# A change to a kernel

A Trainium2 kernel in Tile. Each change is traced through the code before it is run; then its result is given, and at the end why.

## The inputs

From the reference program:

~~~python
D_MODEL = 1024
BATCH = 1
SEQ = 512
DEPTH = 1
ATT_HEADS = 16
ATT_HEAD_DIM = 64
KV_LATENT = 128
IDX_HEADS = 8
IDX_DIM = 64
TOPK_MAX = 256
Q_BLOCK = 128
REL_BUCKETS = 32
REL_MAX_DIST = 128
SSM_INNER = 2 * D_MODEL
SSM_HEAD_DIM = 64
SSM_HEADS = SSM_INNER // SSM_HEAD_DIM
SSM_GROUPS = 4
SSM_HEADS_PER_GROUP = SSM_HEADS // SSM_GROUPS
SSM_STATE = 128
SSM_CONV = 4
SSM_CHUNK = 128
SSM_XBC = SSM_INNER + 2 * SSM_GROUPS * SSM_STATE
FFN_DIM = 2816
FFN_CONV = 3
EPS = 1e-6
IN_SPLITS = (
    ATT_HEADS * ATT_HEAD_DIM,
    KV_LATENT,
    IDX_HEADS * IDX_DIM,
    IDX_DIM,
    IDX_HEADS,
    SSM_INNER,
    SSM_XBC,
    SSM_HEADS,
    D_MODEL,
    D_MODEL,
)
IN_COLS = sum(IN_SPLITS)
kernel_name = "hybrid_dsa_ssd_convffn_block"
_drawn_inputs = setup_inputs
def setup_inputs(seed: int = 0) -> dict:
    key = jax.random.key(seed)
    ks = jax.random.split(key, 24)
    f32 = jnp.float32
    def nrm(k, shape, scale):
        return jax.random.normal(k, shape, f32) * scale
    def gain(k, shape):
        return 1.0 + 0.05 * jax.random.normal(k, shape, f32)
    dt0 = jnp.exp(jax.random.uniform(ks[8], (DEPTH, SSM_HEADS), f32,
                                     math.log(1e-3), math.log(1e-1)))
    dt_bias = dt0 + jnp.log(-jnp.expm1(-dt0))
    return {
        "x": nrm(ks[0], (BATCH, SEQ, D_MODEL), 1.0),
        "rel_bias": nrm(ks[1], (REL_BUCKETS, ATT_HEADS), 0.5),
        "norm_mix": gain(ks[2], (DEPTH, D_MODEL)),
        "w_in": nrm(ks[3], (DEPTH, D_MODEL, IN_COLS), D_MODEL ** -0.5),
        "kv_norm": gain(ks[4], (DEPTH, KV_LATENT)),
        "w_uk": nrm(ks[5], (DEPTH, ATT_HEADS, ATT_HEAD_DIM, KV_LATENT), ATT_HEAD_DIM ** -0.5),
        "w_uv": nrm(ks[6], (DEPTH, ATT_HEADS, ATT_HEAD_DIM, KV_LATENT), KV_LATENT ** -0.5),
        "conv_ssm_w": nrm(ks[7], (DEPTH, SSM_CONV, SSM_XBC), SSM_CONV ** -0.5),
        "conv_ssm_b": nrm(ks[9], (DEPTH, SSM_XBC), 0.01),
        "dt_bias": dt_bias,
        "a_log": jnp.log(jax.random.uniform(ks[10], (DEPTH, SSM_HEADS), f32, 1.0, 16.0)),
        "d_skip": 1.0 + 0.1 * jax.random.normal(ks[11], (DEPTH, SSM_HEADS), f32),
        "ssm_norm": gain(ks[12], (DEPTH, SSM_INNER)),
        "w_att_out": nrm(ks[13], (DEPTH, ATT_HEADS * ATT_HEAD_DIM, D_MODEL),
                         (ATT_HEADS * ATT_HEAD_DIM) ** -0.5),
        "w_ssm_out": nrm(ks[14], (DEPTH, SSM_INNER, D_MODEL), SSM_INNER ** -0.5),
        "w_out": nrm(ks[15], (DEPTH, D_MODEL, D_MODEL), D_MODEL ** -0.5),
        "norm_ffn": gain(ks[16], (DEPTH, D_MODEL)),
        "w_ffn_up": nrm(ks[17], (DEPTH, D_MODEL, 2 * FFN_DIM), D_MODEL ** -0.5),
        "conv_ffn_w": nrm(ks[18], (DEPTH, FFN_CONV, 2 * FFN_DIM), FFN_CONV ** -0.5),
        "conv_ffn_b": nrm(ks[19], (DEPTH, 2 * FFN_DIM), 0.01),
        "w_ffn_down": nrm(ks[20], (DEPTH, FFN_DIM, D_MODEL), FFN_DIM ** -0.5),
        "norm_final": gain(ks[21], (D_MODEL,)),
    }
def setup_inputs(seed=0):
    import zlib
    import numpy as np
    out = dict(_drawn_inputs(seed))
    spreads = {}
    factors = {'kv_norm': 4.736,
     'conv_ssm_b': 7.456,
     'conv_ffn_b': 8.0,
     'd_skip': 3.111,
     'ssm_norm': 4.827,
     'norm_ffn': 3.183}
    for name, (base, spread) in spreads.items():
        noise = np.random.default_rng([zlib.crc32(name.encode()), seed]).standard_normal(out[name].shape)
        drawn = base * np.exp(spread * noise) if base else spread * noise
        out[name] = __import__('jax').numpy.asarray(drawn.astype(out[name].dtype))
    for name, factor in factors.items():
        out[name] = (out[name] * factor).astype(out[name].dtype)
    return out
~~~

## The kernel

This version passes the check below. Parts that the changes do not touch are left out, as marked.

~~~python
import math
from contextlib import ExitStack
import numpy as np
import concourse.bass as bass
import concourse.tile as tile
from concourse import mybir
F32 = mybir.dt.float32
R32 = mybir.dt.float32r
AF = mybir.ActivationFunctionType
OP = mybir.AluOpType
P = 128
S = 512
NB = S // P
D = 1024
KD = D // P
H = 16
HI = 8
G = 4
HG = 8
NF = 22
EPS = 1e-6
NEG = -1e30
BUCKETS = 32
MAXDIST = 128
UW = 383
SEG = (0, 128, 512, 896)
SEGW = 1408
_P = {}
# ... lines 29 to 33 left out
NPRM = _off
_C = {}
# ... lines 36 to 39 left out
NCST = _off
NKEEP = 384
def _body(ctx, tc, x, prm_d, cst_d, nfin_d, wI_d, wX_d, wSO_d, wQ_d, wG_d, wAO_d, wO_d, wUp_d, wDn_d,
          wkv_d, out):
    nc = tc.nc
    enter = ctx.enter_context
    PS = bass.MemoryType.PSUM
    const = enter(tc.tile_pool(name="const", bufs=1))
    big = enter(tc.tile_pool(name="big", bufs=1))
    wp = enter(tc.tile_pool(name="wp", bufs=3))
    dram = enter(tc.tile_pool(name="dram", bufs=1, space=bass.MemoryType.DRAM))
    pm = enter(tc.tile_pool(name="pm", bufs=4, space=PS))
    pc = enter(tc.tile_pool(name="pc", bufs=4, space=PS))
    def mmt(name):
        return pm.tile([P, 512], F32, tag="mm", name=name)
    def cht(name):
        return pc.tile([P, 512], F32, tag="ch", name=name)
    def f(t):
        return t.bitcast(F32)
    prm = const.tile([P, NPRM], F32, tag="prm", name="prm")
    cst = const.tile([P, NKEEP], F32, tag="cst", name="cst")
    def pv(n, a=0, b=None):
        o, w = _P[n]
        return prm[:, o + a:o + (w if b is None else b)]
    def cv(n):
        o, w = _C[n]
        return cst[:, o:o + w]
    ident = cv("ident")
    def split(hi, lo, src, lo_eng=None):
        nc.scalar.activation(hi, src, AF.Copy)
        (lo_eng or nc.vector).tensor_tensor(lo, src, f(hi), OP.subtract)
    wcnt = [0]
    def weight(src, w=1024):
        i = wcnt[0]
        wcnt[0] += 1
        raw = wp.tile([P, w], F32, tag="wr", name=f"wr{i}", bufs=2)
        nc.sync.dma_start(raw, src)
        hi = wp.tile([P, w], R32, tag="wh", name=f"wh{i}", bufs=3)
        lo = wp.tile([P, w], R32, tag="wl", name=f"wl{i}", bufs=3)
        split(hi, lo, raw, lo_eng=nc.gpsimd)
        return hi, lo
    def mm3(ps, terms):
        seq = [(a[0], b[0]) for a, b in terms] + [(a[0], b[1]) for a, b in terms] + [(a[1], b[0]) for a, b in terms]
        for i, (l, r) in enumerate(seq):
            nc.tensor.matmul(ps, l, r, start=(i == 0), stop=(i == len(seq) - 1))
    def rsqrt(dst, ss, scale, eps, n, pool):
        t = pool.tile([P, n], F32, tag="rsq", name="rsq")
        nc.vector.tensor_scalar(t, ss, scale, eps, OP.mult, OP.add)
        nc.gpsimd.tensor_tensor(dst, t, mhalf[:, :n], OP.pow)
    mhalf = const.tile([P, 8], F32, tag="mhalf", name="mhalf")
    nc.vector.memset(mhalf, -0.5)
    actT = [(big.tile([P, S], R32, tag=f"ah{k}", name=f"hTh{k}"), big.tile([P, S], R32, tag=f"al{k}", name=f"hTl{k}"))
            for k in range(KD)]
    def norm_T(xts, gname, dst, pool, sq, scl):
        for hf in range(2):
            alloc = mmt if hf == 0 else cht
            ps = [alloc(f"nT{gname}{hf}{i}").rearrange("p (k n) -> p k n", k=2) for i in range(KD // 2)]
            for bb in range(2):
                b = 2 * hf + bb
                xn = pool.tile([P, D], F32, tag="xn", name=f"xn{gname}{b}", bufs=4)
                ss = pool.tile([P, 1], F32, tag="nss", name=f"nss{gname}{b}", bufs=4)
                rs = pool.tile([P, 1], F32, tag="nrs", name=f"nrs{gname}{b}", bufs=4)
                if sq[b] == "v":
                    nc.vector.scalar_tensor_tensor(xn, xts[b], 1.0, xts[b], OP.mult, OP.mult, accum_out=ss)
                else:
                    nc.scalar.activation(xn, xts[b], AF.Square, accum_out=ss)
                rsqrt(rs, ss, 1.0 / D, EPS, 1, pool)
                if scl[b] == "a":
                    nc.scalar.activation(xn, xts[b], AF.Copy, scale=rs)
                else:
                    nc.vector.tensor_scalar(xn, xts[b], rs, None, OP.mult)
                for k in range(KD):
                    nc.tensor.transpose(ps[k // 2][:, k % 2, bb * P:(bb + 1) * P], xn[:, k * P:(k + 1) * P], ident)
            hs = slice(hf * 256, (hf + 1) * 256)
            for k in range(KD):
                g = pv(gname, k, k + 1)
                p_ = ps[k // 2][:, k % 2, :]
                nc.scalar.activation(dst[k][0][:, hs], p_, AF.Copy, scale=g)
                nc.vector.scalar_tensor_tensor(dst[k][1][:, hs], p_, g, f(dst[k][0][:, hs]), OP.mult, OP.subtract)
    def proj_half(ps, w, hf):
        hs = slice(hf * 256, (hf + 1) * 256)
        mm3(ps[:, hs], [((w[0][:, k * P:(k + 1) * P], w[1][:, k * P:(k + 1) * P]),
                         (actT[k][0][:, hs], actT[k][1][:, hs])) for k in range(KD)])
    def proj_T(ps, w):
        mm3(ps, [((w[0][:, k * P:(k + 1) * P], w[1][:, k * P:(k + 1) * P]), actT[k]) for k in range(KD)])
    mid_stack = ExitStack()
    mid = mid_stack.enter_context(tc.tile_pool(name="mid", bufs=1, side="right"))
    ckvT = (mid.tile([P, S], R32, tag="ckh", name="ckh"), mid.tile([P, S], R32, tag="ckl", name="ckl"))
    widx = const.tile([P, NB, HI], F32, tag="widx", name="widx")
    msk = mid.tile([P, SEGW], F32, tag="msk", name="msk")
    acD = dram.tile([P, P], F32, tag="acD", name="acD")
    uD = dram.tile([H, UW], F32, tag="uD", name="uD")
    skD = dram.tile([H, P, UW], F32, tag="skD", name="skD")
    ys2 = [big.tile([P, 2, S], F32, tag=f"ys{k}", name=f"ys{k}") for k in range(KD // 2)]
    yssm = [ys2[k // 2][:, k % 2, :] for k in range(KD)]
    yps = ExitStack()
    yp = yps.enter_context(tc.tile_pool(name="yp", bufs=1, side="right"))
    dtS = yp.tile([P, NB, 32], F32, tag="dtS", name="dtS")
    acS = yp.tile([P, NB, 32], F32, tag="acS", name="acS")
    expaq = yp.tile([P, NB, 32], F32, tag="expaq", name="expaq")
    dst8 = yp.tile([P, NB, 32], F32, tag="dst8", name="dst8")
    cdec = yp.tile([P, NB, 32], F32, tag="cdec", name="cdec")
    with tc.tile_pool(name="n1", bufs=2) as n1:
        cs1 = n1.tile([P, NCST - NKEEP], F32, tag="cs1", name="cs1", bufs=1)
        tri, ones, oh = cs1[:, 0:128], cs1[:, 128:256], cs1[:BUCKETS, 256:256 + UW]
        xts = [n1.tile([P, D], F32, tag="x", name=f"x{b}", bufs=4) for b in range(NB)]
        def load_x(b):
            nc.sync.dma_start(xts[b], x[b * P:(b + 1) * P, :])
        load_x(0)
        nc.sync.dma_start(cst, cst_d[:, :NKEEP])
        load_x(1)
        w0 = weight(wI_d[0])
        load_x(2)
        load_x(3)
        w1 = weight(wI_d[1])
        nc.sync.dma_start(prm, prm_d)
        nc.sync.dma_start(cs1, cst_d[:, NKEEP:])
        norm_T(xts, "gmix", actT, n1, "vava", "aavv")
        ps = mmt("pkidx")
        psc = mmt("pcr")
        for hf in range(2):
            proj_half(ps, w0, hf)
            proj_half(psc, w1, hf)
        KI = yp.tile([P, S], R32, tag="yTh0", name="KI")
        kl = n1.tile([P, S], R32, tag="kl", name="kIl", bufs=1)
        nc.scalar.activation(KI[0:64], ps[0:64], AF.Copy)
        nc.vector.tensor_tensor(kl[0:64], ps[0:64], f(KI[0:64]), OP.subtract)
        nc.sync.dma_start(f(KI[64:128]), f(kl[0:64]))
        sw = n1.tile([P, S], F32, tag="sw", name="sw", bufs=1)
        nc.scalar.activation(sw[64:104], ps[64:104], AF.Copy)
        pw = cht("pw")[:, :NB * 40].rearrange("p (a b) -> p a b", a=NB)
        for b in range(NB):
            nc.tensor.transpose(pw[:, b, :], sw[64:104, b * P:(b + 1) * P], ident[64:104, 64:104])
        nc.vector.tensor_copy(widx, pw[:, :, 0:8])
        nc.vector.tensor_tensor(dtS, pw[:, :, 8:40], pv("dtb").unsqueeze(1).to_broadcast([P, NB, 32]), OP.add)
        crT = n1.tile([P, S], F32, tag="crT", name="crT", bufs=1)
        nc.vector.tensor_copy(crT, psc)
        def latent():
            ckv = n1.tile([P, NB, 128], F32, tag="ckv", name="ckv", bufs=1)
            css = n1.tile([P, NB], F32, tag="css", name="css", bufs=1)
            crs = n1.tile([P, NB], F32, tag="crs", name="crs", bufs=1)
            junk = n1.tile([P, 128], F32, tag="junk", name="junk", bufs=1)
            pcs = cht("pcs").rearrange("p (a b) -> p a b", a=NB)
            for b in range(NB):
                nc.tensor.transpose(pcs[:, b, :], crT[:, b * P:(b + 1) * P], ident)
            for b in range(NB):
                nc.scalar.activation(junk, pcs[:, b, :], AF.Square, accum_out=css[:, b:b + 1])
            rsqrt(crs, css, 1.0 / 128, EPS, 4, n1)
            for b in range(NB):
                nc.vector.scalar_tensor_tensor(ckv[:, b, :], pcs[:, b, :], crs[:, b:b + 1], pv("kvg"), OP.mult, OP.mult)
            pk = cht("pckv")
            for b in range(NB):
                nc.tensor.transpose(pk[:, b * P:(b + 1) * P], ckv[:, b, :], ident)
            nc.scalar.activation(ckvT[0], pk, AF.Copy)
            nc.vector.tensor_tensor(ckvT[1], pk, f(ckvT[0]), OP.subtract)
        dx = dtS.rearrange("p a b -> p (a b)")
        e = n1.tile([P, 128], F32, tag="sp_e", name="sp_e", bufs=1)
        z = n1.tile([P, 128], F32, tag="sp_z", name="sp_z", bufs=1)
        z2 = n1.tile([P, 128], F32, tag="sp_z2", name="sp_z2", bufs=1)
        pl = n1.tile([P, 128], F32, tag="sp_p", name="sp_p", bufs=1)
        nc.vector.scalar_tensor_tensor(e, dx, -1.0, dx, OP.mult, OP.max)
        nc.scalar.activation(e, e, AF.Exp, scale=-1.0)
# ... lines 202 to 209 left out
        nc.vector.tensor_scalar(dx, dx, 0.0, None, OP.max)
        nc.vector.scalar_tensor_tensor(dx, pl, 2.0, dx, OP.mult, OP.add)
        av = n1.tile([P, 32], F32, tag="av", name="av", bufs=1)
        nc.scalar.activation(av, pv("alog"), AF.Exp)
        adt = n1.tile([P, NB, 32], F32, tag="adt", name="adt", bufs=1)
        nc.vector.scalar_tensor_tensor(adt, dtS, -1.0, av.unsqueeze(1).to_broadcast([P, NB, 32]), OP.mult, OP.mult)
        adf = adt.rearrange("p a b -> p (a b)")
        pa = cht("pac")
# ... lines 218 to 220 left out
        acT = n1.tile([P, 128], F32, tag="acT", name="acT", bufs=1)
        nc.vector.tensor_copy(acT, pa[:, 128:256])
        nc.sync.dma_start(acD, acT)
        acf = acS.rearrange("p a b -> p (a b)")
        nc.vector.tensor_copy(acf, pa[:, 0:128])
        d8 = dst8.rearrange("p a b -> p (a b)")
# ... lines 227 to 235 left out
        us = n1.tile([H, UW], F32, tag="us", name="us", bufs=1)
# ... lines 237 to 240 left out
    sd = sds.enter_context(tc.tile_pool(name="sd", bufs=2))
    def dup_q(ps, name, tags, pool, scale, bufs):
        out = []
        for hh in range(2):
            r, o = slice(64 * hh, 64 * hh + 64), slice(64 - 64 * hh, 128 - 64 * hh)
            hi = pool.tile([P, S], R32, tag=tags[2 * hh], name=f"{name}h{hh}", bufs=bufs)
            lo = pool.tile([P, S], R32, tag=tags[2 * hh + 1], name=f"{name}l{hh}", bufs=bufs)
            nc.scalar.activation(hi[r], ps[r], AF.Copy, scale=scale)
            nc.vector.scalar_tensor_tensor(lo[r], ps[r], scale, f(hi[r]), OP.mult, OP.subtract)
            nc.sync.dma_start(f(hi[o]), f(hi[r]))
            nc.sync.dma_start(f(lo[o]), f(lo[r]))
            out.append((hi, lo))
        return out
    sc = [msk[:, SEG[i]:SEG[i] + (i + 1) * P] for i in range(NB)]
    for t in range(4):
        qw = weight(wI_d[2 + t])
        ps = mmt(f"pqidx{t}")
        proj_T(ps, qw)
        qI = dup_q(ps, f"qI{t}", ("xv0", "xv1", "Ch", "Cl"), sd, 1.0, 2)
        for hh in range(2):
            h = 2 * t + hh
            for i in range(1, NB):
                n = (i + 1) * P
                pl_ = cht(f"pix{h}_{i}")[:, :n]
                nc.tensor.matmul(pl_, qI[hh][0][:, i * P:(i + 1) * P], KI[:, :n], start=True, stop=False)
                nc.tensor.matmul(pl_, qI[hh][1][:, i * P:(i + 1) * P], KI[:, :n], start=False, stop=True)
                rl = sd.tile([P, S], F32, tag="dec", name=f"rl{h}_{i}", bufs=4)
                nc.scalar.activation(rl[:, :n], pl_, AF.Relu)
# ... lines 269 to 273 left out
    def topk_steps():
        out = []
        for i in range(1, NB):
            n = (i + 1) * P
            m8 = const.tile([P, 8], F32, tag="m8", name=f"m8_{i}", bufs=2)
            def rnd(i=i, n=n, m8=m8, k=0):
                if k == 0:
                    nc.vector.tensor_tensor(sc[i][:, n - P:], sc[i][:, n - P:], cv("maskc"), OP.add)
                nc.vector.max(m8, sc[i])
                nc.vector.match_replace(sc[i], m8, sc[i], -3e38)
                if k == 15:
                    nc.vector.tensor_scalar(sc[i], sc[i], -2e38, NEG, OP.is_lt, OP.mult)
                    nc.vector.tensor_scalar(sc[i], sc[i], NEG, -1.0, OP.subtract, OP.mult)
            out += [lambda r=rnd, k=k: r(k=k) for k in range(16)]
        return out
    def weave(chain, fill):
        total = sum(w for w, _ in chain) or 1
        acc = done = 0
        for w, step in chain:
            step()
            acc += w
            want = int(len(fill) * acc / total + 1e-6)
            for k in range(done, want):
                fill[k]()
            done = want
        for k in range(done, len(fill)):
            fill[k]()
    def proj_steps(name, wsrc, after, parts=2):
        st = {}
        def seq():
            wh, wl = st["w"]
            for a, b in ((wh, 0), (wh, 1), (wl, 0)):
                for k in range(KD):
                    yield a[:, k * P:(k + 1) * P], actT[k][b]
        def part(j):
            def run():
                if j == 0:
                    st["w"] = weight(wsrc)
                    st["ps"] = mmt(name)
                    st["it"] = list(seq())
                for i in range(24 * j // parts, 24 * (j + 1) // parts):
                    nc.tensor.matmul(st["ps"], *st["it"][i], start=(i == 0), stop=(i == 23))
                if j == parts - 1:
                    after(st["ps"])
            return run
        return [part(j) for j in range(parts)]
    def xbc_fill(g, X):
        def conv(j):
            def after(ps):
                ti = 6 * g + j
                u = sd.tile([P, S], F32, tag="u", name=f"u{ti}", bufs=2)
# ... lines 325 to 329 left out
                if j < 4:
                    v = sd.tile([P, S], F32, tag=f"xv{j}", name=f"xv{ti}", bufs=(2, 2, 1, 1)[j])
# ... lines 332 to 336 left out
                hi = sd.tile([P, S], R32, tag=nm + "h", name=f"{nm}h{g}", bufs=1 + (nm == "C"))
                lo = sd.tile([P, S], R32, tag=nm + "l", name=f"{nm}l{g}", bufs=1 + (nm == "C"))
# ... lines 339 to 343 left out
        def btrans():
            pb = cht(f"pB{g}")
            for c in range(NB):
                nc.tensor.transpose(pb[:, c * P:(c + 1) * P], X["Bu"][:, c * P:(c + 1) * P], ident)
            BS = (sd.tile([P, S], R32, tag="BSh", name=f"BSh{g}"), sd.tile([P, S], R32, tag="BSl", name=f"BSl{g}"))
            nc.scalar.activation(BS[0], pb, AF.Copy)
            nc.vector.tensor_tensor(BS[1], pb, f(BS[0]), OP.subtract)
            X["BS"] = BS
# ... lines 352 to 359 left out
    def z_fill(g, Z):
        st = {}
        def step(q4, b2):
            def run():
# ... lines 364 to 368 left out
                for b in (2 * b2, 2 * b2 + 1):
# ... lines 370 to 377 left out
                    if q4 == 3:
                        t = sd.tile([P, S], F32, tag=f"zs{b}", name=f"zs{g}_{b}", bufs=1)
# ... lines 380 to 383 left out
    def so_fill(g, yT, parts=1):
        st = {}
        def step(d, j):
            def run():
                if d % 2 == 0 and j == 0:
                    st["w"] = weight(wSO_d[4 * g + d // 2])
                if j == 0:
                    st["ps"] = mmt(f"pso{g}_{d}")
                wh, wl = st["w"]
                ps = st["ps"]
                sl = [slice(j * 256 + (d % 2) * P, j * 256 + (d % 2) * P + P) for j in range(4)]
                seq = [(a[:, sl[j]], yT[j][b]) for a, b in ((wh, 0), (wh, 1), (wl, 0)) for j in range(4)]
                for i in range(12 * j // parts, 12 * (j + 1) // parts):
                    nc.tensor.matmul(ps, *seq[i], start=(i == 0), stop=(i == 11))
                if j < parts - 1:
                    return
                if g == 0:
                    nc.scalar.activation(yssm[d], ps, AF.Copy)
                else:
                    nc.vector.tensor_tensor(yssm[d], yssm[d], ps, OP.add)
            return run
        return [step(d, j) for d in range(KD) for j in range(parts)]
    def ssd_chain(g, X, Z, uss):
        hs = slice(g * HG, (g + 1) * HG)
        st = {"M": {}, "X2": {}, "y": {}, "xw": {}}
        def bc(t, n, r=HG):
            return t.unsqueeze(2).to_broadcast([P, r, n])
        def prep_cb():
            B, C = X["B"], X["C"]
            pcb = cht(f"pcb{g}")
            for c in range(NB):
                cs = slice(c * P, (c + 1) * P)
                mm3(pcb[:, cs], [((B[0][:, cs], B[1][:, cs]), (C[0][:, cs], C[1][:, cs]))])
            cb = sd.tile([P, NB, P], F32, tag="cb", name=f"cb{g}", bufs=1)
            nc.vector.tensor_tensor(cb, pcb.rearrange("p (a b) -> p a b", a=NB),
                                    cv("cbm").unsqueeze(1).to_broadcast([P, NB, P]), OP.mult)
            st["cb"] = cb
        def prep_x(c):
            cs = slice(c * P, (c + 1) * P)
            px = cht(f"px{g}_{c}")
            for j in range(4):
                nc.tensor.transpose(px[:, j * P:(j + 1) * P], X[j][:, cs], ident)
            px3 = px.rearrange("p (r q) -> p r q", r=HG)
            xdt = sd.tile([P, HG, 64], F32, tag="xdt", name=f"xdt{g}_{c}", bufs=1)
            nc.vector.tensor_tensor(xdt, px3, bc(dtS[:, c, hs], 64), OP.mult)
            y = sd.tile([P, HG, 64], F32, tag="y", name=f"y{g}_{c}", bufs=4)
            nc.vector.tensor_tensor(y, px3, bc(pv("dsk")[:, hs], 64), OP.mult)
            st["y"][c] = y
            for half in range(2):
                X2 = sd.tile([P, 4, 2, 64], R32, tag="X2", name=f"X2{g}_{c}_{half}", bufs=4)
                xh = xdt[:, 4 * half:4 * half + 4, :]
                nc.scalar.activation(X2[:, :, 0, :], xh, AF.Copy)
                nc.vector.tensor_tensor(X2[:, :, 1, :], xh, f(X2[:, :, 0, :]), OP.subtract)
                st["X2"][c, half] = X2
            if c < NB - 1:
                xwh = sd.tile([P, S], R32, tag="xwh", name=f"xwh{g}_{c}", bufs=1)
                xwl = sd.tile([P, S], R32, tag="xwl", name=f"xwl{g}_{c}", bufs=1)
                nc.vector.tensor_tensor(xdt, xdt, bc(dst8[:, c, hs], 64), OP.mult)
                split(xwh, xwl, xdt.rearrange("p r q -> p (r q)"), lo_eng=nc.vector)
                st["xw"][c] = (xwh, xwl)
        def prep_M(c, half):
            r0 = g * HG + 4 * half
            dec = sd.tile([P, 4, P], F32, tag="dec", name=f"dec{g}_{c}_{half}", bufs=4)
            nc.sync.dma_start(dec, bass.AP(tensor=acD.tensor, offset=acD.offset + (c * 32 + r0) * P,
                                           ap=[[0, P], [1, 4 * P]]))
            cbb = st["cb"][:, c, :].unsqueeze(1).to_broadcast([P, 4, P])
            for r in range(4):
                nc.vector.tensor_scalar(dec[:, r, :], dec[:, r, :], acS[:, c, r0 + r:r0 + r + 1], 0.0,
                                        OP.subtract, OP.min)
            nc.scalar.activation(dec, dec, AF.Exp)
            nc.vector.tensor_tensor(dec, dec, cbb, OP.mult)
            Mh = sd.tile([P, 4, P], R32, tag="Mh", name=f"Mh{g}_{c}_{half}", bufs=3)
            Ml = sd.tile([P, 4, P], R32, tag="Ml", name=f"Ml{g}_{c}_{half}", bufs=3)
            split(Mh, Ml, dec, lo_eng=nc.vector)
            st["M"][c, half] = (Mh, Ml)
        def diag(c, half):
            Mh, Ml = st["M"][c, half]
            X2 = st["X2"][c, half]
            py = cht(f"py{g}_{c}_{half}").rearrange("p (r t q) -> p r t q", r=4, t=2)
            for rr in range(4):
                nc.tensor.matmul(py[:, rr], Mh[:, rr, :], X2[:, rr], start=True, stop=False)
                nc.tensor.matmul(py[:, rr, 1, :], Ml[:, rr, :], X2[:, rr, 0, :], start=False, stop=True)
            yh = st["y"][c][:, 4 * half:4 * half + 4, :]
            nc.vector.tensor_tensor(yh, yh, py[:, :, 0, :], OP.add)
            nc.vector.tensor_tensor(yh, yh, py[:, :, 1, :], OP.add)
        def off(c):
            cs = slice(c * P, (c + 1) * P)
            C = X["C"]
            po = cht(f"po{g}_{c}")
            mm3(po, [((C[0][:, cs], C[1][:, cs]), st["H"])])
            t1 = sd.tile([P, HG, 64], F32, tag="xdt", name=f"t1{g}_{c}", bufs=1)
            nc.vector.tensor_tensor(t1, po.rearrange("p (r q) -> p r q", r=HG), bc(expaq[:, c, hs], 64), OP.mult)
            nc.gpsimd.tensor_tensor(st["y"][c], st["y"][c], t1, OP.add)
        def state(c):
            cs = slice(c * P, (c + 1) * P)
            BS = X["BS"]
            pst = cht(f"pst{g}_{c}")
            mm3(pst, [((BS[0][:, cs], BS[1][:, cs]), st["xw"][c])])
            p3 = pst.rearrange("p (r q) -> p r q", r=HG)
            if c == 0:
                st["Hs"] = sd.tile([P, HG, 64], F32, tag="Hs", name=f"Hs{g}", bufs=1)
                nc.vector.tensor_copy(st["Hs"], p3)
            else:
                nc.gpsimd.tensor_tensor(st["Hs"], st["Hs"], bc(cdec[:, c, hs], 64), OP.mult)
                nc.vector.tensor_tensor(st["Hs"], st["Hs"], p3, OP.add)
            Hh = sd.tile([P, S], R32, tag="Hh", name=f"Hh{g}_{c}", bufs=1)
            Hl = sd.tile([P, S], R32, tag="Hl", name=f"Hl{g}_{c}", bufs=1)
            split(Hh, Hl, st["Hs"].rearrange("p r q -> p (r q)"), lo_eng=nc.vector)
            st["H"] = (Hh, Hl)
        def gate(c):
            yf = st["y"][c].rearrange("p r q -> p (r q)")
            nc.vector.tensor_tensor(Z[c], yf, Z[c], OP.mult)
            nc.scalar.activation(yf, Z[c], AF.Square, accum_out=uss[:, c:c + 1])
        def steps(k):
            c, half = k // 2, k % 2
            out = []
            if half == 0 and c > 0:
                out.append((1, lambda: off(c)))
            out.append((2, lambda: diag(c, half)))
            if half == 0 and c < NB - 1:
                out.append((1, lambda: state(c)))
            if half == 0 and c > 0:
                out.append((0, lambda: gate(c - 1)))
            if k + 3 < 2 * NB:
                out.append((0, lambda: prep_M((k + 3) // 2, (k + 3) % 2)))
            if half == 0 and c < NB - 1:
                out.append((1.5, lambda: prep_x(c + 1)))
            return out
# ... lines 512 to 516 left out
    def finish(g, Z, uss, yT):
        def norm():
            urs = const.tile([P, NB], F32, tag="urs", name=f"urs{g}", bufs=2)
            rsqrt(urs, uss, 1.0 / 512, EPS, 4, const)
            for c in range(NB):
                nc.scalar.activation(Z[c], Z[c], AF.Copy, scale=urs[:, c:c + 1])
        def trans():
            for j in range(4):
                pt = cht(f"pyT{g}_{j}")
                for c in range(NB):
                    nc.tensor.transpose(pt[:, c * P:(c + 1) * P], Z[c][:, j * P:(j + 1) * P], ident)
                gv = pv("gss", 4 * g + j, 4 * g + j + 1)
                hi = yp.tile([P, S], R32, tag=f"yTh{j}", name=f"yTh{g}_{j}")
                lo = yp.tile([P, S], R32, tag=f"yTl{j}", name=f"yTl{g}_{j}")
                nc.scalar.activation(hi, pt, AF.Copy, scale=gv)
                nc.vector.scalar_tensor_tensor(lo, pt, gv, f(hi), OP.mult, OP.subtract)
                yT.append((hi, lo))
        return norm, trans
    X = {}
# ... lines 536 to 540 left out
    for g in range(G):
        Z, Xn = {}, {}
        uss = const.tile([P, NB], F32, tag="uss", name=f"uss{g}", bufs=2)
# ... lines 544 to 559 left out
        X = Xn
# ... lines 561 to 564 left out
    last_trans, so_last = prev[1:]
    attT = []
    ao_stack = ExitStack()
    def open_att():
        yps.close()
        ao = ao_stack.enter_context(tc.tile_pool(name="ao", bufs=1, side="right"))
        for k in range(KD):
            attT.append((ao.tile([P, S], R32, tag=f"ath{k}", name=f"ath{k}"),
                         ao.tile([P, S], R32, tag=f"atl{k}", name=f"atl{k}")))
    wkv = []
    def load_kv():
        for i, nm in enumerate(("uk", "uv")):
            raw = wp.tile([P, 1024], F32, tag="wr", name="wr" + nm, bufs=2)
            nc.sync.dma_start(raw, wkv_d[i])
            hi = ap_.tile([P, 1024], R32, tag=nm + "h", name=nm + "h", bufs=1)
            lo = ap_.tile([P, 1024], R32, tag=nm + "l", name=nm + "l", bufs=1)
            split(hi, lo, raw, lo_eng=nc.gpsimd)
            wkv.append((hi, lo))
    qTs, kTs, Vs, prs, PTs = {}, {}, {}, {}, {}
    KOF = (0, 512, 1024, 896)
    def v_step(qd):
        def run():
            V = ap_.tile([P, NB, 4, P], R32, tag="V", name=f"V{qd}", bufs=1)
# ... lines 588 to 601 left out
    def q_steps(p):
        def after(ps):
            qTs[p] = dup_q(ps, f"qT{p}", ("qh0", "ql0", "qh1", "ql1"), ap_, 0.125, 2)
        def k_step():
# ... lines 606 to 608 left out
            kl = ap_.tile([P, S], R32, tag="tmp", name=f"kl{p}", bufs=1)
            kTs[p] = []
            for hh in range(2):
                r, o = slice(64 * hh, 64 * hh + 64), slice(64 - 64 * hh, 128 - 64 * hh)
                kt = ap_.tile([P, S], R32, tag=f"kT{hh}", name=f"kT{p}_{hh}")
# ... lines 614 to 618 left out
    def gs_steps(p):
        def after(ps):
            tg = ap_.tile([P, S], F32, tag="tmp", name=f"tgs{p}", bufs=1)
            nc.scalar.activation(tg, ps, AF.Tanh, scale=0.5)
            nc.vector.scalar_tensor_tensor(yssm[p], tg, 1.0, yssm[p], OP.add, OP.mult)
        return proj_steps(f"pgs{p}", wG_d[8 + p], after, 4)
    def logits(h):
# ... lines 626 to 628 left out
        T = ap_.tile([P, 256], F32, tag="T", name=f"T{h}")
        nc.sync.dma_start(T, bass.AP(tensor=skD.tensor, offset=skD.offset + h * P * UW + 127,
                                     ap=[[UW - 1, P], [1, 256]]))
        bm = ap_.tile([P, SEGW], F32, tag="bm", name=f"bm{h}", bufs=1)
# ... lines 633 to 641 left out
        pr = ap_.tile([P, SEGW], F32, tag="pr", name=f"pr{h}")
        mx = ap_.tile([P, NB], F32, tag="mx", name=f"mx{h}")
        sm = ap_.tile([P, NB], F32, tag="sm", name=f"sm{h}")
        def lg(i):
            o, n = SEG[i], (i + 1) * P
            pl_ = cht(f"pl{h}_{i}")[:, :n]
            nc.tensor.matmul(pl_, qh[:, i * P:(i + 1) * P], kt[:, :n], start=True, stop=False)
            nc.tensor.matmul(pl_, ql[:, i * P:(i + 1) * P], kt[:, :n], start=False, stop=True)
            nc.vector.tensor_tensor_reduce(pr[:, o:o + n], pl_, bm[:, o:o + n], 1.0, -3e38, OP.add, OP.max,
                                           mx[:, i:i + 1])
        def soft():
            nc.vector.tensor_scalar(mx, mx, -1.0, None, OP.mult)
            for i in range(NB):
                o, n = SEG[i], (i + 1) * P
                nc.scalar.activation(pr[:, o:o + n], pr[:, o:o + n], AF.Exp, bias=mx[:, i:i + 1],
                                     accum_out=sm[:, i:i + 1])
            nc.vector.reciprocal(sm, sm)
            for i in range(NB):
                o, n = SEG[i], (i + 1) * P
                nc.vector.tensor_scalar(pr[:, o:o + n], pr[:, o:o + n], sm[:, i:i + 1], None, OP.mult)
            prs[h] = pr
        return [lambda i=i: lg(i) for i in range(NB)] + [soft]
    def ptrans(h):
        pr = prs[h]
        PT = (ap_.tile([P, 1280], R32, tag="PTh", name=f"PTh{h}", bufs=1),
              ap_.tile([P, 1280], R32, tag="PTl", name=f"PTl{h}", bufs=1))
        PTs[h] = PT
        def one(bk, kbs):
            pt = cht(f"pPT{h}_{bk}")
            w = 0
            for kb in kbs:
                for i in range(kb, NB):
                    nc.tensor.transpose(pt[:, w:w + P], pr[:, SEG[i] + kb * P:SEG[i] + (kb + 1) * P], ident)
                    w += P
            o = KOF[kbs[0]]
            nc.scalar.activation(PT[0][:, o:o + w], pt[:, :w], AF.Copy)
            nc.vector.tensor_tensor(PT[1][:, o:o + w], pt[:, :w], f(PT[0][:, o:o + w]), OP.subtract)
        return [lambda a=a: one(*a) for a in enumerate(((0,), (1, 3), (2,)))]
    crs = {}
    def pav_(h):
        p, hh = h // 2, h % 2
        r, o_ = slice(64 * hh, 64 * hh + 64), slice(64 - 64 * hh, 128 - 64 * hh)
        V, PT = Vs[p // 2], PTs[h]
# ... lines 685 to 690 left out
        hi, lo = attT[p]
        if hh == 0:
            crs[p] = ap_.tile([P, S], F32, tag="cr", name=f"cr{p}", bufs=1)
# ... lines 694 to 696 left out
    def att_split(p):
        hi, lo = attT[p]
        s_ = crs[p]
        eng = nc.vector if p >= 6 else nc.gpsimd
        eng.tensor_tensor(s_, s_, f(lo), OP.add)
        split(hi, lo, s_, lo_eng=eng)
    sds.close()
    at = ExitStack()
    ap_ = at.enter_context(tc.tile_pool(name="at", bufs=2))
# ... lines 706 to 751 left out
    nx = nxs.enter_context(tc.tile_pool(name="nx", bufs=1, side="right"))
    mps = ExitStack()
    mp = mps.enter_context(tc.tile_pool(name="mp", bufs=1))
    mg = []
    for d in range(KD):
        ps = mmt(f"pga{d}")
        proj_T(ps, weight(wG_d[d]))
        tg = mp.tile([P, S], F32, tag="tg", name=f"tga{d}", bufs=2)
        nc.scalar.activation(tg, ps, AF.Tanh, scale=0.5)
        ps = cht(f"pao{d}")
        wh, wl = weight(wAO_d[d])
        mm3(ps, [((wh[:, k * P:(k + 1) * P], wl[:, k * P:(k + 1) * P]), attT[k]) for k in range(KD)])
        nc.vector.scalar_tensor_tensor(tg, tg, 1.0, ps, OP.add, OP.mult)
        nc.vector.tensor_tensor(tg, tg, yssm[d], OP.add)
        hi = mp.tile([P, S], R32, tag=f"mh{d}", name=f"mh{d}", bufs=1)
        lo = mp.tile([P, S], R32, tag=f"ml{d}", name=f"ml{d}", bufs=1)
        split(hi, lo, tg)
        mg.append((hi, lo))
    x1 = [big.tile([P, D], F32, tag=f"ys{b}", name=f"x1{b}") for b in range(NB)]
    for b in range(NB):
        nc.sync.dma_start(x1[b], x[b * P:(b + 1) * P, :])
    po8 = [[(mmt if b * 2 + hf < 4 else cht)(f"pwo{b}_{hf}") for hf in range(2)] for b in range(NB)]
    def wout(k, b, w):
        bs = slice(b * P, (b + 1) * P)
        for hf in range(2):
            ws = slice(hf * 512, (hf + 1) * 512)
            for i, (l, r) in enumerate(((mg[k][0], w[0]), (mg[k][0], w[1]), (mg[k][1], w[0]))):
                nc.tensor.matmul(po8[b][hf], l[:, bs], r[:, ws], start=(k == 0 and i == 0),
                                 stop=(k == KD - 1 and i == 2))
# ... lines 781 to 796 left out
    with tc.tile_pool(name="ff", bufs=2) as ff:
        aT = []
        for j in range(NF):
# ... lines 800 to 806 left out
            for s in range(2):
# ... lines 808 to 811 left out
                u = ff.tile([P, S], F32, tag=f"fu{s}", name=f"fu{t}")
# ... lines 813 to 820 left out
            hi = ff.tile([P, S], R32, tag=f"fh{j}", name=f"fh{j}", bufs=1)
            lo = ff.tile([P, S], R32, tag=f"fl{j}", name=f"fl{j}", bufs=1)
# ... lines 823 to 825 left out
        LAST = 3
        held = []
        def down(k, b, w, hf):
            bs = slice(b * P, (b + 1) * P)
            ws = slice(hf * 512, (hf + 1) * 512)
            for i, (l, r) in enumerate(((aT[k][0], w[0]), (aT[k][0], w[1]), (aT[k][1], w[0]))):
                nc.tensor.matmul(po8[b][hf], l[:, bs], r[:, ws], start=(k == 0 and i == 0),
                                 stop=(k == NF - 1 and i == 2))
# ... lines 834 to 839 left out
        nfin = ff.tile([P, D], F32, tag="nfin", name="nfin", bufs=1)
        nc.sync.dma_start(nfin, nfin_d)
        def last(b, ss):
            rs = ff.tile([P, 1], F32, tag="nrs", name=f"frs{b}")
            nc.vector.tensor_tensor(ss[:, 0:1], ss[:, 0:1], ss[:, 1:2], OP.add)
            rsqrt(rs, ss[:, 0:1], 1.0 / D, EPS, 1, ff)
            nc.scalar.activation(x1[b][:, :512], x1[b][:, :512], AF.Copy, scale=rs)
            nc.scalar.dma_start(out[b * P:(b + 1) * P, :512], x1[b][:, :512])
            nc.vector.scalar_tensor_tensor(x1[b][:, 512:], x1[b][:, 512:], rs, nfin[:, 512:], OP.mult, OP.mult)
            nc.sync.dma_start(out[b * P:(b + 1) * P, 512:], x1[b][:, 512:])
        for b in range(NB):
            ss = ff.tile([P, 2], F32, tag="nss", name=f"fss{b}", bufs=3)
            xn = ff.tile([P, D], F32, tag="xn", name=f"fxn{b}", bufs=1)
# ... lines 853 to 861 left out
def _bucket(dist):
    n = np.maximum(dist, 0)
    me = BUCKETS // 2
    large = me + (np.log(np.maximum(n, 1).astype(np.float32) / me) / np.float32(math.log(MAXDIST / me))
                  * (BUCKETS - me)).astype(np.int32)
    return np.where(n < me, n, np.minimum(large, BUCKETS - 1))
# ... lines 868 to 870 left out
    def put(n, v):
        o, w = _C[n]
        c[:v.shape[0], o:o + w] = v
# ... lines 874 to 880 left out
def _coltile(w):
    k, n = w.shape
    return np.ascontiguousarray(w.reshape(k // P, P, n // P, P).transpose(2, 1, 0, 3)).reshape(n // P, P, k)
def _pack(inp):
    L = {k: np.asarray(v) for k, v in inp.items()}
# ... lines 886 to 888 left out
    def rep(v):
        return np.tile(v[None, :], (P, 1))
    def cols(v):
        return v.reshape(-1, P).T
# ... lines 893 to 898 left out
    def put(n, v):
        a, b = _P[n]
        prm[:v.shape[0], a:a + b] = v
# ... lines 902 to 930 left out
def _build(arrays):
    import concourse.bacc as bacc
    nc = bacc.Bacc("TRN2", target_bir_lowering=False, num_devices=1)
    args = [nc.dram_tensor(n, a.shape, mybir.dt.from_np(a.dtype), kind="ExternalInput").ap()
            for n, a in arrays.items()]
    args.append(nc.dram_tensor("out_0_dram", (S, D), F32, kind="ExternalOutput").ap())
    with tile.TileContext(nc) as tc:
        with ExitStack() as ctx:
            _body(ctx, tc, *args)
    return nc
def kernel(**inputs):
    from concourse.bass_utils import run_bass_kernel_spmd
    arrays = _pack(inputs)
    nc = _build(arrays)
    r = run_bass_kernel_spmd(nc, [arrays], core_ids=[0])
    return r.results[0]["out_0_dram"].reshape(1, S, D)
~~~

## The check

Each version is built for the chip and then run in the instruction-level simulator with its race detector on. The run must end, and the outputs must be finite and agree with the reference within bounds. A version can fail by a data race, a semaphore race, a deadlock, NaN or inf, wrong values, a read of memory that it has not written, or a refusal by the build. The simulator fills memory that was never written with NaN and refuses most reads of bytes that still belong to an earlier tile. Tile gives a tile its slot at its first write; tiles of one tag take their slots in the order in which the code first writes them, while other ready work may be reordered; a deadlock over slots is found when the kernel is built. The race detector takes semaphore waits and drains, with what follows from them, as order. Queue order serves between TensorE's matmuls and transposes, except in the row-tile case below; on another engine it does not order a compute instruction's write after an earlier compute instruction's read, whatever the distance. It also counts as data races, when nothing orders them, two engines on one PSUM bank and 32-partition quadrant, reads included; two matmuls from different row tiles of one tiling mode into one bank and quadrant; and two Pool instructions in which different Q7 cores both read or both write the same 16 partitions, the cores being counted from each operand's start partition. A wait on an engine's compute instruction covers its earlier compute instructions. Most reads of SBUF or PSUM bytes last written under another tensor's name are refused, padding included.

## Change 1, to the kernel above

~~~diff
--- before.py
+++ after.py
@@ -69,11 +69,16 @@
         nc.scalar.activation(hi, src, AF.Copy)
         (lo_eng or nc.vector).tensor_tensor(lo, src, f(hi), OP.subtract)
     wcnt = [0]
-    def weight(src, w=1024):
+    def fetch(src, w=1024):
         i = wcnt[0]
         wcnt[0] += 1
         raw = wp.tile([P, w], F32, tag="wr", name=f"wr{i}", bufs=2)
         nc.sync.dma_start(raw, src)
+        return i, raw
+    def weight(src, w=1024):
+        return halves(fetch(src, w), w)
+    def halves(fetched, w=1024):
+        i, raw = fetched
         hi = wp.tile([P, w], R32, tag="wh", name=f"wh{i}", bufs=3)
         lo = wp.tile([P, w], R32, tag="wl", name=f"wl{i}", bufs=3)
         split(hi, lo, raw, lo_eng=nc.gpsimd)
@@ -122,6 +127,7 @@
                          (actT[k][0][:, hs], actT[k][1][:, hs])) for k in range(KD)])
     def proj_T(ps, w):
         mm3(ps, [((w[0][:, k * P:(k + 1) * P], w[1][:, k * P:(k + 1) * P]), actT[k]) for k in range(KD)])
+    yb = enter(tc.tile_pool(name="yb", bufs=1, side="right"))
     mid_stack = ExitStack()
     mid = mid_stack.enter_context(tc.tile_pool(name="mid", bufs=1, side="right"))
     ckvT = (mid.tile([P, S], R32, tag="ckh", name="ckh"), mid.tile([P, S], R32, tag="ckl", name="ckl"))
@@ -130,7 +136,7 @@
     acD = dram.tile([P, P], F32, tag="acD", name="acD")
     uD = dram.tile([H, UW], F32, tag="uD", name="uD")
     skD = dram.tile([H, P, UW], F32, tag="skD", name="skD")
-    ys2 = [big.tile([P, 2, S], F32, tag=f"ys{k}", name=f"ys{k}") for k in range(KD // 2)]
+    ys2 = [yb.tile([P, 2, S], F32, tag=f"ys{k}", name=f"ys{k}") for k in range(KD // 2)]
     yssm = [ys2[k // 2][:, k % 2, :] for k in range(KD)]
     yps = ExitStack()
     yp = yps.enter_context(tc.tile_pool(name="yp", bufs=1, side="right"))
@@ -148,19 +154,20 @@
         load_x(0)
         nc.sync.dma_start(cst, cst_d[:, :NKEEP])
         load_x(1)
-        w0 = weight(wI_d[0])
+        w0 = fetch(wI_d[0])
         load_x(2)
         load_x(3)
-        w1 = weight(wI_d[1])
+        w1 = fetch(wI_d[1])
         nc.sync.dma_start(prm, prm_d)
         nc.sync.dma_start(cs1, cst_d[:, NKEEP:])
-        norm_T(xts, "gmix", actT, n1, "vava", "aavv")
+        norm_T(xts, "gmix", actT, n1, "vvaa", "aavv")
+        w0, w1 = halves(w0), halves(w1)
         ps = mmt("pkidx")
         psc = mmt("pcr")
         for hf in range(2):
             proj_half(ps, w0, hf)
             proj_half(psc, w1, hf)
-        KI = yp.tile([P, S], R32, tag="yTh0", name="KI")
+        KI = big.tile([P, S], R32, tag="yTh0", name="KI")
         kl = n1.tile([P, S], R32, tag="kl", name="kIl", bufs=1)
         nc.scalar.activation(KI[0:64], ps[0:64], AF.Copy)
         nc.vector.tensor_tensor(kl[0:64], ps[0:64], f(KI[0:64]), OP.subtract)
@@ -174,6 +181,12 @@
         nc.vector.tensor_tensor(dtS, pw[:, :, 8:40], pv("dtb").unsqueeze(1).to_broadcast([P, NB, 32]), OP.add)
         crT = n1.tile([P, S], F32, tag="crT", name="crT", bufs=1)
         nc.vector.tensor_copy(crT, psc)
+        pqs = []
+        def pqidx():
+            t = len(pqs)
+            pqs.append(mmt(f"pqidx{t}"))
+            proj_T(pqs[t], weight(wI_d[2 + t]))
+        pqidx()
         def latent():
             ckv = n1.tile([P, NB, 128], F32, tag="ckv", name="ckv", bufs=1)
             css = n1.tile([P, NB], F32, tag="css", name="css", bufs=1)
@@ -214,6 +227,7 @@
         adt = n1.tile([P, NB, 32], F32, tag="adt", name="adt", bufs=1)
         nc.vector.scalar_tensor_tensor(adt, dtS, -1.0, av.unsqueeze(1).to_broadcast([P, NB, 32]), OP.mult, OP.mult)
         adf = adt.rearrange("p a b -> p (a b)")
+        pqidx()
         pa = cht("pac")
         nc.tensor.matmul(pa[:, 0:128], tri, adf, start=True, stop=True)
         nc.tensor.matmul(pa[:, 128:256], adf, tri, start=True, stop=True)
@@ -253,10 +267,9 @@
         return out
     sc = [msk[:, SEG[i]:SEG[i] + (i + 1) * P] for i in range(NB)]
     for t in range(4):
-        qw = weight(wI_d[2 + t])
-        ps = mmt(f"pqidx{t}")
-        proj_T(ps, qw)
-        qI = dup_q(ps, f"qI{t}", ("xv0", "xv1", "Ch", "Cl"), sd, 1.0, 2)
+        qI = dup_q(pqs[t], f"qI{t}", ("xv0", "xv1", "Ch", "Cl"), sd, 1.0, 2)
+        if t < 2:
+            pqidx()
         for hh in range(2):
             h = 2 * t + hh
             for i in range(1, NB):
@@ -424,22 +437,21 @@
             for j in range(4):
                 nc.tensor.transpose(px[:, j * P:(j + 1) * P], X[j][:, cs], ident)
             px3 = px.rearrange("p (r q) -> p r q", r=HG)
-            xdt = sd.tile([P, HG, 64], F32, tag="xdt", name=f"xdt{g}_{c}", bufs=1)
-            nc.vector.tensor_tensor(xdt, px3, bc(dtS[:, c, hs], 64), OP.mult)
             y = sd.tile([P, HG, 64], F32, tag="y", name=f"y{g}_{c}", bufs=4)
             nc.vector.tensor_tensor(y, px3, bc(pv("dsk")[:, hs], 64), OP.mult)
             st["y"][c] = y
+            nc.vector.tensor_tensor(px3, px3, bc(dtS[:, c, hs], 64), OP.mult)
             for half in range(2):
                 X2 = sd.tile([P, 4, 2, 64], R32, tag="X2", name=f"X2{g}_{c}_{half}", bufs=4)
-                xh = xdt[:, 4 * half:4 * half + 4, :]
+                xh = px3[:, 4 * half:4 * half + 4, :]
                 nc.scalar.activation(X2[:, :, 0, :], xh, AF.Copy)
                 nc.vector.tensor_tensor(X2[:, :, 1, :], xh, f(X2[:, :, 0, :]), OP.subtract)
                 st["X2"][c, half] = X2
             if c < NB - 1:
                 xwh = sd.tile([P, S], R32, tag="xwh", name=f"xwh{g}_{c}", bufs=1)
                 xwl = sd.tile([P, S], R32, tag="xwl", name=f"xwl{g}_{c}", bufs=1)
-                nc.vector.tensor_tensor(xdt, xdt, bc(dst8[:, c, hs], 64), OP.mult)
-                split(xwh, xwl, xdt.rearrange("p r q -> p (r q)"), lo_eng=nc.vector)
+                nc.vector.tensor_tensor(px3, px3, bc(dst8[:, c, hs], 64), OP.mult)
+                split(xwh, xwl, px)
                 st["xw"][c] = (xwh, xwl)
         def prep_M(c, half):
             r0 = g * HG + 4 * half
@@ -447,14 +459,15 @@
             nc.sync.dma_start(dec, bass.AP(tensor=acD.tensor, offset=acD.offset + (c * 32 + r0) * P,
                                            ap=[[0, P], [1, 4 * P]]))
             cbb = st["cb"][:, c, :].unsqueeze(1).to_broadcast([P, 4, P])
+            pd = cht(f"pd{g}_{c}_{half}").rearrange("p (r q) -> p r q", r=4)
             for r in range(4):
-                nc.vector.tensor_scalar(dec[:, r, :], dec[:, r, :], acS[:, c, r0 + r:r0 + r + 1], 0.0,
+                nc.vector.tensor_scalar(pd[:, r, :], dec[:, r, :], acS[:, c, r0 + r:r0 + r + 1], 0.0,
                                         OP.subtract, OP.min)
-            nc.scalar.activation(dec, dec, AF.Exp)
-            nc.vector.tensor_tensor(dec, dec, cbb, OP.mult)
+            nc.scalar.activation(pd, pd, AF.Exp)
+            nc.vector.tensor_tensor(pd, pd, cbb, OP.mult)
             Mh = sd.tile([P, 4, P], R32, tag="Mh", name=f"Mh{g}_{c}_{half}", bufs=3)
             Ml = sd.tile([P, 4, P], R32, tag="Ml", name=f"Ml{g}_{c}_{half}", bufs=3)
-            split(Mh, Ml, dec, lo_eng=nc.vector)
+            split(Mh, Ml, pd)
             st["M"][c, half] = (Mh, Ml)
         def diag(c, half):
             Mh, Ml = st["M"][c, half]
@@ -464,8 +477,14 @@
                 nc.tensor.matmul(py[:, rr], Mh[:, rr, :], X2[:, rr], start=True, stop=False)
                 nc.tensor.matmul(py[:, rr, 1, :], Ml[:, rr, :], X2[:, rr, 0, :], start=False, stop=True)
             yh = st["y"][c][:, 4 * half:4 * half + 4, :]
-            nc.vector.tensor_tensor(yh, yh, py[:, :, 0, :], OP.add)
+            if c == 0:
+                nc.vector.tensor_tensor(yh, yh, py[:, :, 0, :], OP.add)
+                nc.vector.tensor_tensor(yh, yh, py[:, :, 1, :], OP.add)
+                return
             nc.vector.tensor_tensor(yh, yh, py[:, :, 1, :], OP.add)
+            nc.vector.tensor_tensor(py[:, :, 0, :], py[:, :, 0, :], yh, OP.add)
+            zh = Z[c][:, 256 * half:256 * half + 256].rearrange("p (r q) -> p r q", r=4)
+            nc.vector.tensor_tensor(zh, py[:, :, 0, :], zh, OP.mult)
         def off(c):
             cs = slice(c * P, (c + 1) * P)
             C = X["C"]
@@ -480,19 +499,19 @@
             pst = cht(f"pst{g}_{c}")
             mm3(pst, [((BS[0][:, cs], BS[1][:, cs]), st["xw"][c])])
             p3 = pst.rearrange("p (r q) -> p r q", r=HG)
-            if c == 0:
-                st["Hs"] = sd.tile([P, HG, 64], F32, tag="Hs", name=f"Hs{g}", bufs=1)
-                nc.vector.tensor_copy(st["Hs"], p3)
-            else:
-                nc.gpsimd.tensor_tensor(st["Hs"], st["Hs"], bc(cdec[:, c, hs], 64), OP.mult)
-                nc.vector.tensor_tensor(st["Hs"], st["Hs"], p3, OP.add)
+            if c > 0:
+                nc.vector.tensor_tensor(p3, p3, st["Hs"], OP.add)
             Hh = sd.tile([P, S], R32, tag="Hh", name=f"Hh{g}_{c}", bufs=1)
             Hl = sd.tile([P, S], R32, tag="Hl", name=f"Hl{g}_{c}", bufs=1)
-            split(Hh, Hl, st["Hs"].rearrange("p r q -> p (r q)"), lo_eng=nc.vector)
+            split(Hh, Hl, pst)
+            if c < NB - 2:
+                st["Hs"] = sd.tile([P, HG, 64], F32, tag="Hs", name=f"Hs{g}_{c}", bufs=1)
+                nc.vector.tensor_tensor(st["Hs"], p3, bc(cdec[:, c + 1, hs], 64), OP.mult)
             st["H"] = (Hh, Hl)
         def gate(c):
             yf = st["y"][c].rearrange("p r q -> p (r q)")
-            nc.vector.tensor_tensor(Z[c], yf, Z[c], OP.mult)
+            if c == 0:
+                nc.vector.tensor_tensor(Z[c], yf, Z[c], OP.mult)
             nc.scalar.activation(yf, Z[c], AF.Square, accum_out=uss[:, c:c + 1])
         def steps(k):
             c, half = k // 2, k % 2
@@ -526,8 +545,8 @@
                 for c in range(NB):
                     nc.tensor.transpose(pt[:, c * P:(c + 1) * P], Z[c][:, j * P:(j + 1) * P], ident)
                 gv = pv("gss", 4 * g + j, 4 * g + j + 1)
-                hi = yp.tile([P, S], R32, tag=f"yTh{j}", name=f"yTh{g}_{j}")
-                lo = yp.tile([P, S], R32, tag=f"yTl{j}", name=f"yTl{g}_{j}")
+                hi = big.tile([P, S], R32, tag=f"yTh{j}", name=f"yTh{g}_{j}")
+                lo = big.tile([P, S], R32, tag=f"yTl{j}", name=f"yTl{g}_{j}")
                 nc.scalar.activation(hi, pt, AF.Copy, scale=gv)
                 nc.vector.scalar_tensor_tensor(lo, pt, gv, f(hi), OP.mult, OP.subtract)
                 yT.append((hi, lo))
@@ -566,11 +585,10 @@
     attT = []
     ao_stack = ExitStack()
     def open_att():
-        yps.close()
-        ao = ao_stack.enter_context(tc.tile_pool(name="ao", bufs=1, side="right"))
         for k in range(KD):
-            attT.append((ao.tile([P, S], R32, tag=f"ath{k}", name=f"ath{k}"),
-                         ao.tile([P, S], R32, tag=f"atl{k}", name=f"atl{k}")))
+            pool, th, tl = (big, f"yTh{k}", f"yTl{k}") if k < 4 else (ao, f"ath{k}", f"atl{k}")
+            attT.append((pool.tile([P, S], R32, tag=th, name=f"ath{k}"),
+                         pool.tile([P, S], R32, tag=tl, name=f"atl{k}")))
     wkv = []
     def load_kv():
         for i, nm in enumerate(("uk", "uv")):
@@ -701,6 +719,8 @@
         eng.tensor_tensor(s_, s_, f(lo), OP.add)
         split(hi, lo, s_, lo_eng=eng)
     sds.close()
+    yps.close()
+    ao = ao_stack.enter_context(tc.tile_pool(name="ao", bufs=1))
     at = ExitStack()
     ap_ = at.enter_context(tc.tile_pool(name="at", bufs=2))
     so = so_fill(G - 1, so_last)
@@ -767,7 +787,7 @@
         lo = mp.tile([P, S], R32, tag=f"ml{d}", name=f"ml{d}", bufs=1)
         split(hi, lo, tg)
         mg.append((hi, lo))
-    x1 = [big.tile([P, D], F32, tag=f"ys{b}", name=f"x1{b}") for b in range(NB)]
+    x1 = [yb.tile([P, D], F32, tag=f"ys{b}", name=f"x1{b}") for b in range(NB)]
     for b in range(NB):
         nc.sync.dma_start(x1[b], x[b * P:(b + 1) * P, :])
     po8 = [[(mmt if b * 2 + hf < 4 else cht)(f"pwo{b}_{hf}") for hf in range(2)] for b in range(NB)]
~~~

### Trace

1. The hunks in order.
- `weight` splits into `fetch` (tag `wr`, 2 slots) and `halves` (`wh`, `wl`, 3 slots each).
- Right-side pool `yb` opens beneath `mid`, and `ys{k}` moves there from `big`.
- `w0`, `w1` are fetched early and split after `norm_T`, whose square pattern becomes "vvaa". `KI` moves to `big`, tag `yTh0`.
- `pqidx()` runs the four index projections earlier, in `mm` banks.
- `prep_x` works in place in PSUM `px`. `prep_M` uses a new `ch` bank `pd`.
- `diag` folds the gate multiply for c > 0. `state` reorders the decay.
- `yTh/yTl` move to `big`, and `attT` 0..3 reuse them. `ao` becomes a left pool with k = 4..7, and `yps.close()` moves up.
- `x1` goes to `yb`.

2. Fetch and halves. `w0 = fetch(wI_d[0])` takes `wr` slot 0 and `w1` slot 1. No other `wr` is written until `pqidx()`, by which time `halves` has traced the readers of both. `i` travels with `raw`, so names stay unique. `wh` holds w0, w1 and query weight 0. Query weight 1 needs w0's slot, whose readers are the `proj_half(ps, w0, hf)` calls already traced. No cycle forms.

3. `norm_T` with "vvaa": blocks 0 and 1 square on VectorE, 2 and 3 on ScalarE. Each path writes `xn` and `ss` whole before `rsqrt` and the scaling. The values keep their meaning.

4. Does `pqidx` hit the right weights and banks? At the first call `len(pqs)` = 0, so the source is `wI_d[2]`; then `wI_d[3]` before `pac`; t=0 makes `pqs[2]` from `wI_d[4]`; t=1 makes `pqs[3]` from `wI_d[5]`. The trips t=2 and t=3 only read. The `mm` writes run pkidx, pcr, pq0, pq1 in four slots. pq2 takes the slot of pkidx, last read by `KI`, `kl` and `sw`, all traced earlier. At t=1 pq3 needs pcr's slot, freed by `tensor_copy(crT, psc)`. Even if the left-out lines 227 to 240 use an `mm` bank, at most two banks are held across them. `actT` is not rewritten in this span.

5. `KI` in `big`, tag `yTh0`: its upper half comes by DMA from `kl`, its lower half from ScalarE. The next writer of the tag is `yTh0_0` in `trans`, traced after the index matmuls. Then each group's `hi` waits for the previous group's `so_fill` reads, with one slot as before.

6. `prep_x`, c=0: the transposes fill all 512 columns of `px`. `y` reads the raw values first, then `px3` becomes x·dt, then X2 for both halves reads it, then `px3` becomes x·dt·dst8 for c < 3. That is the old product chain. Is each operand legal? `tensor_tensor(px3, px3, bc(dtS...))` has one PSUM input and one SBUF input, with an fp32 output. `f(X2[:, :, 0, :])` is SBUF. `split(xwh, xwl, px)` leaves out `lo_eng`, so it picks `nc.vector`; GpSimd, which the Trainium skill's PSUM page bars from PSUM, is not chosen. ScalarE's X2 read against VectorE's later overwrite is a dependency on one tile, which Tile tracks with semaphores.

7. `prep_M`: `pd` is written by four `tensor_scalar` calls, r = 0..3, 128 columns each, 512 in all, before the `Exp` reads it. Nothing unwritten is read. `cbb`, `dec` and `acS` are in SBUF, and the one PSUM input is `pd`. The Trainium skill's PSUM page says VectorE and ScalarE writes leave the `has_written` bits alone. Could a later tenant accumulate on leftovers? The printed later TensorE users of `ch` start with `start=True` or a transpose, so they overwrite. For `diag`, each rr starts fresh over its 128 columns, and the second matmul on `py[:, rr, 1, :]` comes before the next rr's clear.

8. Do four `ch` slots still suffice? `pd` is filled and drained inside `prep_M`; `px`, `po`, `py` and `pst` likewise inside their functions. No printed chain function keeps a `ch` tile for a later step. `z_fill`'s PSUM lines are left out; its banks may be held between steps, but the passing chain already obtained slots beside them, and `pd` needs only one at a time.

9. `diag`, c=0: unchanged, and `gate(0)` multiplies. For c=1, half 0: `steps(2)` emits `off(1)` first, so `y[1]` has its off-diagonal part. Then yh += py1, py0 += yh, and Z[1][:, 0:256] = py0·Z. Half 1 at k=3 covers 256:512. `gate(1)` at k=4 only squares the product into `yf`, with the accumulation. For c=3 halves 0 and 1 come at k=6 and 7; the closing `gate(3)` is in the left-out lines of `ssd_chain`. Shapes are [P,4,64] throughout. Each VectorE instruction has one PSUM tensor: `py[:, :, 1, :]` with `yh`, then `py[:, :, 0, :]` with `yh`, then with `zh`.

10. `Z[c]` is now needed at `diag(c, 0)`, ahead of `gate(c)`. At k=2, `diag(1,0)` precedes `gate(0)`, so `Z[1]` is looked up before `Z[0]` ever was. Is it there? `z_fill` creates the tiles at `q4 == 3`, with b in pairs (0,1) and (2,3), but the weaving is in lines 544 to 559, left out. If the fill runs before the chain, nothing changes; if woven late, the build would stop. The printed lines do not settle it, so it remains a risk only.

11. `state`: c=0 splits S0, then Hs = S0·cdec[1]. At c=1, p3 = S1 + Hs, split, and Hs = p3·cdec[2]. At c=2, p3 = S2 + Hs, and no new Hs, since `c < NB - 2` is false. The old recurrence gives the same H. With one `Hs` slot, the c=1 tile is first written after `p3` has consumed the old one. `cdec` is written in n1 before any chain.

12. Pool moves. Right: yb, mid, yp. `yps.close()` leaves yp after all chains; `yT` is in `big`, so `so_fill(G - 1, so_last)` still has its tiles. `open_att` refers to `ao`, assigned before any possible call in the later lines. `ath0` in `yTh0` waits for the last so reads, which preceded the old `yps.close()` in `open_att`. Left: ao, at, then mp above ao. The closing order of `mps`, `nxs`, `ao_stack` is left out.

13. Space. Through the chains the sum only moves 16 KiB each way. In attention, big's 16 KiB plus ao's 16 KiB equals the old 32 KiB. In `ff`, big's yT tiles stay: 16 KiB more. Printed parts in bytes: big 49152, yb 16384, wp 32768, fh/fl 90112, fu 8192, nfin and xn 8192, together 204800. The usable amount on the SBUF page is about 212992. `prm` and hidden `ff` tiles are left out, so the total cannot be formed; about 8 KiB remains for them.

14. `x1` reuses `ys{b}` with the same 4096 bytes, after the merge read `yssm[d]`.

15. Weighing. No certain fault appears in the printed lines. The open risks are a build refusal over `ff` space or pool order, then the earlier `Z[c]` lookup. The riskiest new access is the gate product reading `st["y"][c]` in `diag`, closed by `out.append((1, lambda: off(c)))` standing ahead of the diag step. The forecast is a pass, with build refusal as the main alternative.

Verdict before the run: it passes the check (chance of passing: 77 in 100).

### Result

The version passed the check. It also gave the right result on a Trainium2 chip.

## Why change 1 passed

A near version produced NaN or inf:

~~~text
NonfiniteError: dt.float32@dec1_0_1_2022_set:[[512, 128], [1, 512]]_acted has 3453 nonfinite elements, 5.26885986328125%
~~~

From that version to this one (the hunks that bear on the fault; 16 others are left out):

~~~diff
--- before.py
+++ after.py
@@ -448,10 +460,13 @@
                                            ap=[[0, P], [1, 4 * P]]))
             cbb = st["cb"][:, c, :].unsqueeze(1).to_broadcast([P, 4, P])
-            nc.vector.tensor_tensor(dec, dec, bc(acS[:, c, r0:r0 + 4], P, 4), OP.subtract)
-            nc.scalar.activation(dec, dec, AF.Exp)
-            nc.vector.scalar_tensor_tensor(dec, dec, 1.0, cbb, OP.min, OP.mult)
+            pd = cht(f"pd{g}_{c}_{half}").rearrange("p (r q) -> p r q", r=4)
+            for r in range(4):
+                nc.vector.tensor_scalar(pd[:, r, :], dec[:, r, :], acS[:, c, r0 + r:r0 + r + 1], 0.0,
+                                        OP.subtract, OP.min)
+            nc.scalar.activation(pd, pd, AF.Exp)
+            nc.vector.tensor_tensor(pd, pd, cbb, OP.mult)
             Mh = sd.tile([P, 4, P], R32, tag="Mh", name=f"Mh{g}_{c}_{half}", bufs=3)
             Ml = sd.tile([P, 4, P], R32, tag="Ml", name=f"Ml{g}_{c}_{half}", bufs=3)
-            split(Mh, Ml, dec, lo_eng=nc.vector)
+            split(Mh, Ml, pd)
             st["M"][c, half] = (Mh, Ml)
         def diag(c, half):
~~~

The easiest place to break is the exponential in `prep_M`. `dec` loads cumulative decay along the free axis and subtracts `acS` per partition. `adt` carries the factor -1.0 on positive products, so the sum falls with position, and on the acausal side the difference is positive and can be large. The version keeps `0.0, OP.subtract, OP.min` in each `tensor_scalar`, now written to `pd`, so `nc.scalar.activation(pd, pd, AF.Exp)` sees nothing above 0 and returns at most 1. The `cbb` product comes after that.

The near version subtracts with `OP.subtract` alone, runs `nc.scalar.activation(dec, dec, AF.Exp)`, and applies `OP.min` with 1.0 only afterwards. Its message names `dec1_0_1` with suffix `acted` and 3453 nonfinite elements: group 1, chunk 0, half 1, right at the activation's output, before the later clamp could turn inf into 1. That the overflow is on the acausal side is likely from the code; the message gives no positions. The deciding rule, that a nonfinite result of an activation fails, comes from the check and the message. The clamp already stood in the passing kernel; this change rewrites its destination and leaves its order. Whether the late clamp would give right values on a chip is not run.

The trace in hindsight. Step 7 comes nearest, but besides operand placement and the `has_written` bits it checks only that `pd` is fully written before `Exp`; no step tests the exponent's sign or the `OP.min` before it, so the real risk was passed over. Steps 6, 9 and 11 close the operand rules, the gate order and the recurrence.

False: step 13, "about 8 KiB remains for them". Its list omits printed `cst`, 384 columns of 4 bytes, 1536 bytes; about 212,800 - 204800 - 1536 leaves at most about 6,500, less the small `const` tiles.

Steps 4, 8, 10, 12 and 13 rested partly on left-out lines. The result settles their doubts: an `mm` bank used in left-out lines, PSUM banks held by `z_fill`, the earlier `Z[c]` lookup, pool closing order and `ff` space.

To carry over. When a decay computation is moved to other buffers, check that the exponent is still clamped to at most 0 before `Exp` over the masked-out side too, since a clamp after it leaves a nonfinite intermediate that this check refuses.
